# A change to a kernel

A Trainium2 kernel in raw Bass. Each change is traced through the code before it is run; then its result is given, and at the end why.

## The inputs

From the reference program:

~~~python
D_MODEL = 1024
BATCH = 1
SEQ = 512
DEPTH = 1
D_CONV = D_MODEL
CONV_A_WIDTH = 31
D_RNN = 1536
N_RNN_HEADS = 16
RNN_HEAD_DIM = D_RNN // N_RNN_HEADS
CONV_B_WIDTH = 4
LRU_C = 8.0
D_FF = 4 * D_MODEL
EPS = 1e-6
SPLITS = (D_CONV, D_CONV, D_RNN, D_RNN, D_MODEL, D_MODEL)
D_IN = sum(SPLITS)
DEPTH_2 = 2
N_A_LAYERS = DEPTH_2 // 2
N_B_LAYERS = DEPTH_2 - N_A_LAYERS
HGRN_EXPAND = 128
HGRN_HEADS = D_MODEL // HGRN_EXPAND
HGRN_DK = HGRN_EXPAND
HGRN_DV = D_MODEL // HGRN_HEADS
HGRN_CHUNK = 64
MLA_HEADS = 16
MLA_NOPE = 128
MLA_ROPE = 64
MLA_V = 128
MLA_Q_LORA = 256
MLA_KV_LORA = 256
ROPE_THETA = 10000.0
QBLOCK = 128
D_FF_2 = 4 * D_MODEL
_drawn_inputs = setup_inputs
def setup_inputs(seed=0):
    out = dict(first_inputs(seed))
    for name, value in second_inputs(seed + 1).items():
        if name != "x":
            out[name + "_2"] = value
    return out
def setup_inputs(seed=0):
    import zlib
    import numpy as np
    out = dict(_drawn_inputs(seed))
    spreads = {}
    factors = {'g_mix': 4.281,
     'conv_a_b': 2.858,
     'ln_g': 5.279,
     'ln_b': 6.024,
     'b_rg_a': 8.0,
     'b_rg_x': 8.0,
     'g_mlp': 2.754,
     'hgrn_norm_2': 3.411,
     'hgrn_g_norm_2': 4.615,
     'mla_norm_2': 8.0,
     'mla_q_norm_2': 8.0,
     'kv_in_norm_2': 8.0,
     'kv_norm_2': 8.0,
     'final_norm_2': 8.806,
     'mlp_norm_2': 3.877}
    for name, (base, spread) in spreads.items():
        noise = np.random.default_rng([zlib.crc32(name.encode()), seed]).standard_normal(out[name].shape)
        drawn = base * np.exp(spread * noise) if base else spread * noise
        out[name] = __import__('jax').numpy.asarray(drawn.astype(out[name].dtype))
    for name, factor in factors.items():
        out[name] = (out[name] * factor).astype(out[name].dtype)
    return out
~~~

## The kernel

This version passes the check below. Parts that the changes do not touch are left out, as marked.

~~~python
from contextlib import ExitStack
import numpy as np
import concourse.bass as bass
from concourse import mybir
P = 128
T = 512
TB = T // P
D = 1024
KD = D // P
D_RNN = 1536
RT = D_RNN // P
TAPS_A = 31
TAPS_B = 4
HEADS_H = 8
HEADS_M = 16
# ... lines 16 to 46 left out
FIRST = {}
_at = 0
for _name, _n in CHUNKS:
    FIRST[_name] = _at
    _at += _n
N_CHUNKS = _at
MASK_COLUMNS = len(LEVELS) * 64 + P
BAND = [(0, 0), (1, 0), (0, 1), (1, 1), (2, 1), (1, 2), (2, 2)]
def build_program(nc, a, out):
    ctx = ExitStack()
    with ctx:
        top = [nc.sbuf_base + (-nc.sbuf_base) % 32]
        def place(name, shape, dt, at=None):
# ... lines 60 to 73 left out
        tmp, a_tmp = place("tmp", [P, 4, T], F32)
        rst, a_rst = place("rst", [P, 2, T], F32)
        X, _ = place("X", [P, KD, T], F32)
        XH, a_xh = place("XH", [P, KD, T], F32R)
        XL, _ = place("XL", [P, KD, T], F32R)
        S = top[0]
        TILE = T * 4
        x_tm, _ = place("x_tm", [P, TB, D], F32, S)
        CO, _ = place("CO", [P, KD, T], F32, S)
        LR, _ = place("LR", [P, 6, T], F32, S)
        MH, _ = place("MH", [P, KD, T], F32R, S)
        V, _ = place("V", [P, RT, T], F32, S + 8 * TILE)
        VGH, _ = place("VGH", [P, RT, T], F32R, S + 8 * TILE)
        G, _ = place("G", [P, RT, T], F32, S + 20 * TILE)
        VGL, _ = place("VGL", [P, RT, T], F32R, S + 20 * TILE)
        XBR_MORE = RT * 4 * 4
        XBR, _ = place("XBR", [P, RT, 4 + T], F32, S + 20 * TILE)
        SBG, _ = place("SBG", [P, KD, T], F32, S + 32 * TILE + XBR_MORE)
        ML, _ = place("ML", [P, KD, T], F32R, S + 32 * TILE + XBR_MORE)
        GA, _ = place("GA", [P, KD, T], F32, S + 40 * TILE + XBR_MORE)
        M, _ = place("M", [P, KD, T], F32, S + 40 * TILE + XBR_MORE)
        PAD = TAPS_A - 1
        UP, _ = place("UP", [P, 2, PAD + T], F32, a_tmp + 2 * TILE)
        VH, _ = place("VH", [P, 3, T], F32R, a_tmp)
        VL, _ = place("VL", [P, 3, T], F32R, a_tmp + 3 * TILE)
        assert a_rst == a_tmp + 4 * TILE
        at_end = S + 48 * TILE + XBR_MORE
        FH, _ = place("FH", [P, KD, T], F32R, S)
        FL, _ = place("FL", [P, KD, T], F32R, S + KD * TILE)
        base = S
        OH, _ = place("OH", [P, KD, T], F32R, base)
        OL, _ = place("OL", [P, KD, T], F32R, base + 8 * TILE)
# ... lines 106 to 119 left out
        HR, HZ, HQ, HK, HF, HGATE, HVF, HV, HE, HP, HQD, HKD, HEB, HSG, reset, HKT, HS, masks = made
        AH, _ = place("AH", [P, HEADS_M, T], F32R, a_xh)
        AL, _ = place("AL", [P, HEADS_M, T], F32R, S)
        base = S + 16 * TILE
        KN, _ = place("KN", [P, 4, T], F32, base)
        QN, _ = place("QN", [P, 4, T], F32, base + 4 * TILE)
        VT, _ = place("VT", [P, TB, 512], F32, base + 8 * TILE)
        TRIANGLE = TB * (TB + 1) // 2 * P
        PM, _ = place("PM", [P, 2, TRIANGLE], F32, base + 12 * TILE)
        PT, _ = place("PT", [P, TRIANGLE], F32, base + 17 * TILE)
        QR, _ = place("QR", [P, 4, T], F32, base + 20 * TILE)
        KR, _ = place("KR", [P, T], F32, base + 24 * TILE)
# ... lines 132 to 135 left out
        CKH, _ = place("CKH", [P, 2, T], F32R, base + 28 * TILE)
        CKL, _ = place("CKL", [P, 2, T], F32R, base + 30 * TILE)
        CQH, _ = place("CQH", [P, 2, T], F32R, a_tmp)
        CQL, _ = place("CQL", [P, 2, T], F32R, a_tmp + 2 * TILE)
        CQ, _ = place("CQ", [P, 8, T], F32, S + 8 * TILE)
        CK, _ = place("CK", [P, 8, T], F32, S)
        XH2, _ = place("XH2", [P, KD, T], F32R, base)
        XL2, _ = place("XL2", [P, KD, T], F32R, base + 8 * TILE)
# ... lines 144 to 146 left out
        ps = ctx.enter_context(nc.psum_tensor("ps", [P, 8, T], F32))
# ... lines 148 to 150 left out
        halves = sem("halves")
# ... lines 152 to 159 left out
        def s_(name):
            if name not in S_:
                S_[name] = sem(name)
            return S_[name]
# ... lines 164 to 171 left out
        def att(name, value):
            return s_(taken_over[name][0]), value + taken_over[name][1]
# ... lines 174 to 193 left out
        def sig(n, what):
            return s_(kind_of[n] + "_" + what)
        def at(n, what, value):
            stages = kinds[kind_of[n]]
            return sig(n, what), value + sum(signals(m, what) for m in stages[:stages.index(n)])
        def half_at(c, j=1):
            return 2 * c + (5 + j)
        def col(name, k=0, n=1):
            return vec[:, COLUMN[name] + k:COLUMN[name] + k + n]
# ... lines 203 to 214 left out
        class Count:
# ... lines 216 to 221 left out
            def wait(self, value=None):
                self.eng.wait_ge(self.sem, self.at if value is None else value)
        def inverse_act(act, n, width, dst=None):
            act.activation(rst[:, 0], ps[:, 7], ACT.Ln, bias=col("eps"), scale=1.0 / width).then_inc(sig(n, "ln"), 1)
            act.wait_ge(*at(n, "ln", 1))
            act.activation(rst[:, 1] if dst is None else dst, rst[:, 0], ACT.Exp, scale=-0.5)\
                .then_inc(sig(n, "inv"), 1)
        def norm_act(act, n, ready, split=True, first=None):
            for k in range(KD):
                act.wait_ge(*ready(k))
                if k >= 4:
                    act.wait_ge(*at(n, "mean", k - 3))
                act.activation(tmp[:, k % 4], X[:, k], ACT.Square).then_inc(sig(n, "sq"), 1)
            if first is not None:
# ... lines 236 to 238 left out
            if split:
                for k in range(KD):
                    act.wait_ge(*at(n, "t", k + 1))
                    act.activation(XH[:, k], tmp[:, 2 + k % 2], ACT.Copy).then_inc(sig(n, "hi"), 1)
        def norm_pe(pe, n):
            for k in range(KD):
                pe.wait_ge(*at(n, "sq", k + 1))
                pe.matmul(ps[:, 7], ones[:], tmp[:, k % 4], start=k == 0, stop=k == KD - 1)\
                    .then_inc(sig(n, "mean"), 1)
        def norm_dve(dve, n, gain, off=0, split=True, invert=True):
            if invert:
                dve.wait_ge(*at(n, "inv", 1))
            for k in range(KD + 1):
                if k < KD:
                    if split and k >= 2:
                        dve.wait_ge(*at(n, "lo", k - 1))
                    dve.scalar_tensor_tensor(tmp[:, 2 + k % 2] if split else X[:, k], X[:, k],
                                             col(gain, off + k), rst[:, 1], ALU.mult, ALU.mult)\
                        .then_inc(sig(n, "t"), 1)
                if split and k >= 1:
# ... lines 259 to 294 stand in the diff
        block = ctx.enter_context(nc.Block())
        @block.sync
        def _(sp):
            sp.dma_start(ident[:], a["ident"]).then_inc(ident_in, 16)
            for h in range(2):
                cols = slice(h * 512, h * 512 + 512)
                sp.dma_start(x_tm[:, :, cols], a["x"][:, :, cols].rearrange("b (t p) d -> p (b t) d", p=P)).then_inc(x_in[h], 16)
            sp.dma_start(vec[:], a["vectors"]).then_inc(consts_in, 16)
# ... lines 303 to 305 left out
            def load8(c, s, w, col0, row0=0, waited=False):
# ... lines 307 to 309 left out
                for h in range(2):
                    sp.dma_start(v[:, 4 * h:4 * h + 4],
                                 w[bass.ds(row0 + 512 * h, 512), bass.ds(col0, 256)]
                                 .rearrange("(k p) n -> p k n", p=P)).then_inc(raw_in[s], 16)
            def load1(c, s, w, col0, kt):
                slot_free(c)
                v = raw[:, s, 0:kt * P].rearrange("p (k n) -> p k n", k=kt)
                for h in range(2):
                    sp.dma_start(v[:, h * kt // 2:(h + 1) * kt // 2],
                                 w[h * kt * P // 2:(h + 1) * kt * P // 2, bass.ds(col0, P)]
# ... lines 320 to 335 left out
            with sp.Fori(0, 4) as i:
# ... lines 337 to 357 left out
                sp.sem_inc(raw_in[0], 32)
                slot_free(2 * i + c + 1)
                sp.sem_inc(s_("slot_seen"), 1)
# ... lines 361 to 448 left out
        def _(act):
            def split_hi(c, s):
                act.wait_ge(raw_in[s], 16 * (c - s) + 32)
                act.wait_ge(halves, 2 * c + 2)
                act.activation(w_hi[:, s], raw[:, s], ACT.Copy).then_inc(hi_done, 1)
# ... lines 454 to 474 left out
            with act.Fori(0, 4) as i:
                for j in range(4):
                    act.wait_ge(halves, half_at(2 * i + c + j // 2, j % 2))
# ... lines 478 to 485 left out
            def gelu_act(g):
                for j in range(3):
# ... lines 488 to 490 left out
                    act.activation(ps[:, 4 + j], G[:, 3 * g + j], ACT.Square).then_inc(s_("gb_zz"), 1)
# ... lines 492 to 500 left out
            act.activation(rst[:, 1], ps[:, 7], ACT.Copy, scale=1.0 / D).then_inc(s_("mu_done"), 1)
            for k in range(KD):
# ... lines 503 to 505 left out
                act.activation(tmp[:, k % 4], CO[:, k], ACT.Square).then_inc(s_("xc_sq"), 1)
            c = FIRST["sa"]
            act.wait_ge(s_("u_done"), KD)
            for i in range(2):
                for j in range(4):
                    act.wait_ge(halves, half_at(2 * i + c + j // 2, j % 2))
# ... lines 512 to 518 left out
                if i == 0:
# ... lines 520 to 523 left out
                    act.activation(rst[:, 1], rst[:, 0], ACT.Exp, scale=-0.5).then_inc(s_("ln_inv"), 1)
                    for k in range(KD):
# ... lines 526 to 528 left out
                        act.activation(tmp[:, k % 4], CO[:, k], ACT.Sigmoid, bias=col("ln_b", k)).then_inc(s_("ln_sg"), 1)
            act.wait_ge(halves, half_at(c + 3))
            for k in range(KD):
                act.wait_ge(s_("ln_u"), k + 1)
                act.activation(XH[:, k], CO[:, k], ACT.Copy).then_inc(s_("uh_done"), 1)
# ... lines 534 to 536 left out
            with act.Fori(0, 4) as i:
                act.wait_ge(halves, half_at(2 * i + c))
# ... lines 539 to 545 left out
                split_hi(2 * i + c + 2, 0)
                for j in range(3):
                    act.wait_ge(s_("lru_r"), 3 * i + j + 1)
                    act.wait_ge(s_("lru_iv"), 3 * i + j + 1)
                    act.activation(LR[:, 3 + j], LR[:, j], ACT.Tanh, scale=small[:, bass.ds(3 * i + 60 + j, 1)])\
                        .then_inc(s_("lru_t"), 1)
                for j in range(3):
                    act.wait_ge(s_("lru_t"), 3 * i + j + 1)
                    act.activation(LR[:, j], LR[:, j], ACT.Exp, scale=small[:, bass.ds(3 * i + 24 + j, 1)])\
                        .then_inc(s_("lru_e"), 1)
                for j in range(3):
                    act.activation(LR[:, 3 + j], LR[:, 3 + j], ACT.Sqrt, scale=-1.0).then_inc(s_("lru_s"), 1)
                split_hi(2 * i + c + 3, 1)
            c = FIRST["bo"]
            with act.Fori(0, 2) as i:
                for j in range(4):
                    act.wait_ge(s_("m_done"), 4 * i + j + 5)
# ... lines 563 to 577 stand in the diff
                            act.activation(FH[:, bass.ds(4 * i + j, 1)], tmp[:, j % 2:j % 2 + 1], ACT.Square)\
# ... lines 579 to 603 stand in the diff
                act.wait_ge(s_("f_sums"), n + 1)
                act.activation(rst[:, n], ps[:, 7] if n == 0 else rst[:, 1], ACT.Ln, bias=col("eps"), scale=1.0 / D)\
                    .then_inc(s_("f_ln"), 1)
                act.wait_ge(s_("f_ln"), n + 1)
                act.activation(rst[:, n], rst[:, n], ACT.Exp, scale=-0.5).then_inc(s_("f_r"), 1)
            c = FIRST["hg"]
            def gates_act(h, before=True):
                act.wait_ge(s_("h_q0"), h + 1)
                act.activation(HSG[:, 0], HZ[:], ACT.Sigmoid).then_inc(s_("hq_sg"), 1)
                act.wait_ge(s_("h_f0"), h + 1)
                act.activation(HF[:], HF[:], ACT.Sigmoid).then_inc(s_("hf_sg"), 1)
                split_hi(2 * h + c + 2, 0)
# ... lines 616 to 618 left out
            def decays_act(h, n):
# ... lines 620 to 628 left out
                split_hi(2 * h + c + 3, 1)
            def values_act(h, n):
                act.wait_ge(s_("h_vt"), h + 1)
                act.activation(HV[:, n].rearrange("p b v -> p (b v)"), ps[:, 3], ACT.Copy).then_inc(s_("h_v"), 1)
            def head_act(h, n, more=True):
# ... lines 634 to 637 left out
                act.activation(HKT[:].rearrange("p b d -> p (b d)"), ps[:, 7, 0:384], ACT.Copy).then_inc(s_("h_kt_c"), 1)
# ... lines 639 to 641 left out
                act.activation(tmp[:, 0], ps[:, 6], ACT.Square).then_inc(s_("h_sq"), 1)
# ... lines 643 to 645 left out
                act.activation(rst[:, 0], ps[:, 7], ACT.Ln, bias=col("eps"), scale=1.0 / P).then_inc(s_("h_ms"), 1)
                act.wait_ge(s_("h_ms"), h + 2)
                act.activation(rst[:, 1], rst[:, 0], ACT.Exp, scale=-0.5).then_inc(s_("h_inv"), 1)
                act.wait_ge(s_("h_t2"), h + 1)
                act.activation(OH[:, bass.ds(h, 1)], tmp[:, 1:2], ACT.Copy).then_inc(s_("oh_done"), 1)
            act.sem_inc(s_("h_ms"), 1)
            gates_act(0)
            decays_act(0, 0)
            values_act(0, 0)
            with act.Fori(0, HEADS_H // 2 - 1) as i:
                for n in range(2):
# ... lines 657 to 678 stand in the diff
                    act.activation(W[:, 4 + k], W[:, k], ACT.Square).then_inc(sig(n, "sq"), 1)
            def small_rest(n, W, hi):
                act.wait_ge(*at(n, "mean", 1))
                inverse_act(act, n, LORA, W[:, 6])
                for k in range(2):
                    act.wait_ge(*at(n, "t", k + 1))
                    act.activation(hi[:, k], W[:, 2 + k], ACT.Copy).then_inc(sig(n, "hi"), 1)
            small_squares("cq", CQ)
            split_hi(c + 4, 0)
            small_rest("cq", CQ, CQH)
            small_squares("ckv", CK)
            split_hi(c + 5, 1)
            small_rest("ckv", CK, CKH)
            c = FIRST["att"]
            act.sem_inc(att("a_exp", 0)[0], 4)
            act.sem_inc(att("a_ptc", 0)[0], 2)
            with act.Fori(0, 4) as i:
                for h in range(4):
                    act.wait_ge(halves, half_at(2 * i + c, 0))
                    act.activation(QN[:, h], ps[:, h], ACT.Copy).then_inc(att("qn_done", 0)[0], 1)
                for h in range(2):
                    act.wait_ge(halves, half_at(2 * i + c, 1))
                    act.activation(QR[:, 2 + h], ps[:, 4 + h], ACT.Copy).then_inc(att("qr_raw", 0)[0], 1)
                split_hi(2 * i + c + 2, 0)
                for h in range(4):
                    act.wait_ge(halves, half_at(2 * i + c + 1, 0))
                    act.activation(KN[:, h], ps[:, h], ACT.Copy).then_inc(att("kn_done", 0)[0], 1)
                for b in range(TB):
                    act.wait_ge(halves, half_at(2 * i + c + 1, 1))
                    act.activation(VT[:, b], ps[:, 4 + b], ACT.Copy).then_inc(att("vt_done", 0)[0], 1)
                split_hi(2 * i + c + 3, 1)
                def exps(h):
                    for b in range(TB):
                        act.wait_ge(*att("a_nmax", 16 * i + 4 * h + b + 1))
                        act.wait_ge(*att("a_pt", 16 * i + 4 * h + b + 1))
                        act.activation(PM[:, h % 2, rows(b)], ps[:, b, 0:(b + 1) * P], ACT.Exp,
                                       bias=small[:, 100 + b:101 + b], scale=SCALE,
                                       accum_out=small[:, 104 + b:105 + b]).then_inc(att("a_exp", 0)[0], 1)
                def turned(h):
                    for b in range(TB):
                        act.wait_ge(*att("a_pt", 16 * i + 4 * h + b + 9))
                        act.wait_ge(*att("a_pv", 4 * i + h + 1))
                        act.activation(PT[:, rows(b)], ps[:, 4 + b % 2, 0:(b + 1) * P], ACT.Copy).then_inc(att("a_ptc", 0)[0], 1)
                def out_hi(h):
                    act.wait_ge(*att("a_pv", 4 * i + h + 2))
                    act.activation(AH[:, bass.ds(4 * i + h, 1)], ps[:, 6:7], ACT.Copy).then_inc(att("ah_done", 0)[0], 1)
                exps(0)
                for h in range(4):
                    if h < 3:
# ... lines 728 to 744 stand in the diff
            act.wait_ge(s_("y_inv"), 1)
            act.activation(small[:, 100:104], small[:, 96:100], ACT.Exp, scale=-0.5).then_inc(s_("y_inv"), 1)
            act.wait_ge(s_("y_inv"), 2)
            for n in range(0, 2 * TB, 2):
                act.wait_ge(s_("y_turned"), n + 1)
                act.activation(y_half(n), ps[:, Y_BANKS[n]], ACT.Copy, scale=small[:, 100 + n % TB:101 + n % TB])\
                    .then_inc(s_("y_act"), 1)
        @block.vector
        def _(dve):
# ... lines 754 to 759 left out
            lam.put(dve.tensor_scalar(nl, col("lam", 0, 12), -1.0, None, ALU.mult))
            lam.wait()
            lam.put(dve.tensor_tensor(ab, nl, col("lam", 0, 12), ALU.max))
# ... lines 763 to 765 left out
            lc.put(dve.tensor_scalar(sm, e, 2.0, None, ALU.add))
# ... lines 767 to 774 left out
            for n in range(15, 1, -2):
                lc.wait()
                lc.put(dve.scalar_tensor_tensor(rr, rr, 1.0 / n, sm, ALU.add, ALU.mult))
            lc.wait()
            lc.put(dve.scalar_tensor_tensor(rr, rr, 1.0, zz, ALU.add, ALU.mult))
            lc.put(dve.tensor_scalar(nl, nl, 0.0, -4.0, ALU.max, ALU.mult))
            lc.wait()
            dve.scalar_tensor_tensor(ch, rr, -8.0, nl, ALU.mult, ALU.add).then_inc(s_("ch_done"), 1)
            dve.wait_ge(s_("ch_done"), 1)
            dve.tensor_scalar(e, ch, 2.0, None, ALU.mult).then_inc(s_("ch_done"), 1)
            dve.wait_ge(*at("n_mix", "lo", KD))
# ... lines 786 to 789 left out
            def conv_a(i):
# ... lines 791 to 795 left out
                for tap in range(TAPS_A):
                    for n in range(2):
# ... lines 798 to 801 left out
                        if tap == 0:
                            dve.wait_ge(s_("u_done"), 2 * i + n + 1)
                            dve.tensor_scalar(acc, src, w, dcol("conv_a_b", 2 * i + n), ALU.mult, ALU.add).then_inc(cs, 1)
                        elif tap == 1:
                            dve.tensor_scalar(acc, src, w, None, ALU.mult).then_inc(cs, 1)
                        else:
                            dve.wait_ge(cs, base + 2 * (tap - 2) + n + 1)
                            dve.scalar_tensor_tensor(dst, src, w, acc, ALU.mult, ALU.add).then_inc(cs, 1)
                for n in range(2):
                    t = bass.ds(2 * i + n, 1)
                    dve.wait_ge(cs, base + 2 * (TAPS_A - 1) + n + 1)
                    dve.tensor_tensor(CO[:, t], ps[:, 4 + n:5 + n], tmp[:, n:n + 1], ALU.add).then_inc(cs, 1)
# ... lines 814 to 816 left out
            for i in range(3):
                for k in range(TAPS_B):
                    for j in range(4):
# ... lines 820 to 825 left out
                        if k == 0:
# ... lines 827 to 829 left out
                            dve.tensor_scalar(acc, src, w, col("conv_b_b", t), ALU.mult, ALU.add).then_inc(part, 1)
# ... lines 831 to 852 left out
            for k in range(KD):
                dve.tensor_tensor(CO[:, k], CO[:, k], rst[:, 1], ALU.subtract).then_inc(s_("xc_done"), 1)
# ... lines 855 to 871 left out
            def gate_input(i):
                for j in range(3):
                    dve.tensor_scalar(VH[:, j:j + 1], V[:, bass.ds(3 * i + j, 1)], 1.0, None, ALU.mult).then_inc(s_("vh_done"), 1)
                for j in range(3):
                    dve.wait_ge(s_("vh_done"), 3 * i + j + 1)
                    dve.tensor_tensor(VL[:, j:j + 1], V[:, bass.ds(3 * i + j, 1)], VH[:, j:j + 1].bitcast(F32),
                                      ALU.subtract).then_inc(s_("vl_done"), 1)
            dve.sem_inc(s_("lru_done"), 3)
            dve.sem_inc(s_("ma_done"), 2)
            dve.wait_ge(s_("ln_u"), KD)
            gate_input(0)
            for k in range(KD):
                dve.wait_ge(s_("uh_done"), k + 1)
                dve.tensor_tensor(XL[:, k], CO[:, k], XH[:, k].bitcast(F32), ALU.subtract).then_inc(s_("ul_done"), 1)
            def group(i, last=False):
                tiles = [(j, bass.ds(3 * i + j, 1), 3 * i + j + 1) for j in range(3)]
                dve.wait_ge(halves, half_at(2 * i + c))
# ... lines 889 to 894 left out
                for j in range(2):
                    dve.wait_ge(halves, half_at(2 * i + c + 1, j))
                    m = M[:, bass.ds(2 * i + j, 1)]
                    dve.tensor_tensor(m, m, ps[:, 6 + j:7 + j], ALU.mult).then_inc(s_("ma_done"), 1)
                for j, t, n in tiles:
                    dve.wait_ge(s_("lru_e"), n)
                    dve.wait_ge(s_("lru_s"), n)
                    dve.scalar_tensor_tensor(LR[:, 3 + j], LR[:, j], 1.0, LR[:, 3 + j], ALU.add, ALU.mult)\
# ... lines 903 to 910 left out
                for j, t, n in tiles:
                    dve.wait_ge(s_("lru_b"), n)
                    v = V[:, t].rearrange("p a t -> p (a t)")
                    dve.tensor_tensor_scan(v, LR[:, j], v, 0.0, ALU.mult, ALU.add).then_inc(s_("lru_done"), 1)
# ... lines 915 to 920 left out
                for j, t, n in tiles:
                    dve.wait_ge(s_("vg_hi"), n)
                    dve.tensor_tensor(VGL[:, t], G[:, t], VGH[:, t].bitcast(F32), ALU.subtract).then_inc(s_("vg_lo"), 1)
# ... lines 924 to 927 left out
            dve.sem_inc(s_("m_done"), 4)
            dve.sem_inc(s_("yb_evac"), 4)
            c = FIRST["bo"]
            with dve.Fori(0, 2) as i:
                for j in range(4):
                    t = bass.ds(4 * i + j, 1)
                    dve.wait_ge(halves, half_at(4 * i + c + j))
                    dve.tensor_tensor(SBG[:, t], ps[:, BO_BANKS[j]:BO_BANKS[j] + 1], SBG[:, t], ALU.mult)\
                        .then_inc(s_("yb_evac"), 1)
                    dve.wait_ge(s_("yb_evac"), 4 * i + j + 5)
# ... lines 938 to 955 stand in the diff
                            t, t2 = tmp[:, j % 2:j % 2 + 1], tmp[:, 2 + j % 2:3 + j % 2]
                            dve.wait_ge(halves, half_at(8 * q + 2 * i + c + j // 2, j % 2))
                            dve.wait_ge(*at(n, "fl", f + 3))
                            dve.scalar_tensor_tensor(t, ps[:, j:j + 1], 0.0, rst[:, 1:2], ALU.max, ALU.mult)\
                                .then_inc(sig(n, "t"), 1)
                            dve.wait_ge(*at(n, "t", f + 5))
                            dve.tensor_tensor(t2, t, t, ALU.mult).then_inc(sig(n, "sq"), 1)
                            dve.wait_ge(*at(n, "sq", f + 1))
# ... lines 964 to 1001 stand in the diff
                            mk[:, 0:7 * 64].rearrange("p (l c t) -> p l c t", l=7, c=1).to_broadcast([P, 7, TB, 64]))\
                .then_inc(s_("h_ready"), 1)
            dve.tensor_copy(masks[:, 7 * 256:9 * 256].rearrange("p (c t) -> p c t", c=TB),
                            mk[:, 7 * 64:MASK_COLUMNS].rearrange("p (c t) -> p c t", c=1).to_broadcast([P, TB, P]))\
                .then_inc(s_("h_ready"), 1)
            dve.wait_ge(s_("lb_done"), 1)
            dve.tensor_scalar(small[:, 112:120], small[:, 88:96], -1.0, 1.0, ALU.mult, ALU.add).then_inc(s_("h_ready"), 1)
            fr = chain
            dve.wait_ge(s_("f_r"), 1)
            dve.wait_ge(s_("f_mm"), 2)
            fr.put(dve.tensor_tensor(rst[:, 1], ps[:, 6], rst[:, 0], ALU.mult))
            fr.wait()
            dve.tensor_tensor(rst[:, 1], rst[:, 1], rst[:, 0], ALU.mult).then_inc(s_("f_sums"), 1)
            dve.wait_ge(s_("f_r"), 2)
            fr.put(dve.tensor_tensor(HR[:], rst[:, 0], rst[:, 1], ALU.mult))
            fr.wait()
            dve.wait_ge(s_("h_ready"), 4)
            c = FIRST["hg"]
            def gates_dve(h):
                dve.wait_ge(halves, half_at(2 * h + c, 1))
                dve.tensor_tensor(HZ[:], ps[:, 0], HR[:], ALU.mult).then_inc(s_("h_q0"), 1)
                dve.tensor_tensor(HF[:], ps[:, 1], HR[:], ALU.mult).then_inc(s_("h_f0"), 1)
            def levels_dve(h):
                for l in range(len(LEVELS) + 1):
# ... lines 1026 to 1028 left out
                    dve.sem_inc(s_("h_g_seen"), 1)
                    if l == 0:
                        dve.copy_predicated(HP[:], masks[:, 7 * 256:9 * 256], ps[:, 6]).then_inc(s_("h_g_free"), 1)
                    else:
                        m = LEVELS[l - 1]
                        dve.copy_predicated(
                            HP[:].rearrange("p (g u t) -> p g u t", u=2, t=m)[:, :, 1],
                            masks[:, (l - 1) * 256:l * 256].rearrange("p (g t) -> p g t", t=m),
                            ps[:, 4 + (l - 1) % 2, 0:256].rearrange("p (g t) -> p g t", t=m)).then_inc(s_("h_g_free"), 1)
            def decays_dve(h, n):
# ... lines 1039 to 1042 left out
                dve.tensor_scalar(HF[:], HF[:], small[:, bass.ds(h + 112, 1)], small[:, bass.ds(h + 88, 1)],
                                  ALU.mult, ALU.add).then_inc(hc, 1)
                dve.wait_ge(hc, 2 * h + 1)
                dve.tensor_scalar(HK[:], HF[:], -1.0, 1.0, ALU.mult, ALU.add).then_inc(hc, 1)
# ... lines 1047 to 1050 left out
                dve.tensor_tensor_scan(b, reset[:], b, 0.0, ALU.mult, ALU.add).then_inc(s_("h_scan"), 1)
# ... lines 1052 to 1056 left out
                for l, m in enumerate(LEVELS):
# ... lines 1058 to 1060 left out
                    dve.tensor_tensor(ev[:, :, 0], ref, bv[:, :, 0], ALU.subtract).then_inc(s_("h_arg"), 1)
                    dve.tensor_tensor(ev[:, :, 1], bv[:, :, 1], ref, ALU.subtract).then_inc(s_("h_arg"), 1)
            def rest_dve(h, n):
                dve.wait_ge(halves, half_at(2 * h + c + 1, 1))
# ... lines 1065 to 1079 left out
            def head_dve(h, n, more=True):
# ... lines 1081 to 1089 left out
                for b_ in range(3):
                    st = ps[:, 7, b_ * P:(b_ + 1) * P]
                    if b_ == 0:
                        dve.tensor_copy(HS[:, 0], st).then_inc(s_("h_s"), 1)
                    else:
                        dve.wait_ge(s_("h_s"), 3 * h + b_)
                        dve.scalar_tensor_tensor(HS[:, b_], HS[:, b_ - 1], HEB[:, n, b_ * P + P - 1:b_ * P + P], st,
                                                 ALU.mult, ALU.add).then_inc(s_("h_s"), 1)
# ... lines 1098 to 1100 left out
                dve.scalar_tensor_tensor(tmp[:, 1], ps[:, 6], col("hgrn_g_norm_2"), rst[:, 1], ALU.mult, ALU.mult)\
                    .then_inc(s_("h_t1"), 1)
                dve.wait_ge(s_("h_t1"), h + 2)
                dve.tensor_tensor(tmp[:, 1], tmp[:, 1], HGATE[:, n], ALU.mult).then_inc(s_("h_t2"), 1)
                dve.wait_ge(s_("oh_done"), h + 1)
                dve.tensor_tensor(OL[:, bass.ds(h, 1)], tmp[:, 1:2], OH[:, bass.ds(h, 1)].bitcast(F32), ALU.subtract)\
                    .then_inc(s_("ho_done"), 1)
            dve.sem_inc(s_("h_t1"), 1)
            gates_dve(0)
            decays_dve(0, 0)
            rest_dve(0, 0)
            decayed_dve(0, 0)
            chain.at += KD
            for k in range(KD):
                dve.scalar_tensor_tensor(X[:, k], X[:, k], col("g_final", k), rst[:, 0], ALU.mult, ALU.mult)\
                    .then_inc(chain.sem, 1)
            with dve.Fori(0, HEADS_H // 2 - 1) as i:
                for n in range(2):
# ... lines 1119 to 1130 stand in the diff
                for k in range(2):
                    dve.wait_ge(halves, ready[k])
                    dve.tensor_tensor(W[:, k], ps[:, bank + k], rst[:, 1], ALU.mult).then_inc(sig(n, "c"), 1)
            def small_norm_dve(n, W, gain, hi, lo):
                dve.wait_ge(*at(n, "inv", 1))
                for k in range(2):
                    dve.scalar_tensor_tensor(W[:, 2 + k], W[:, k], col(gain, k), W[:, 6], ALU.mult, ALU.mult)\
                        .then_inc(sig(n, "t"), 1)
                for k in range(2):
                    dve.wait_ge(*at(n, "hi", k + 1))
                    dve.tensor_tensor(lo[:, k], W[:, 2 + k], hi[:, k].bitcast(F32), ALU.subtract).then_inc(sig(n, "lo"), 1)
            small_copy("cq", CQ, 4, [half_at(c), half_at(c + 1)])
            small_copy("ckv", CK, 0, [half_at(c + 2, 0), half_at(c + 2, 1)])
            small_norm_dve("cq", CQ, "mla_q_norm_2", CQH, CQL)
            dve.wait_ge(halves, half_at(c + 3))
            dve.tensor_tensor(QR[:, 2], ps[:, 2], rst[:, 1], ALU.mult).then_inc(s_("kr_raw"), 1)
# ... lines 1147 to 1153 left out
            kc.put(dve.tensor_tensor(KR[:], KR[:], CK[:, 7], ALU.add))
            kc.wait()
            small_norm_dve("ckv", CK, "kv_norm_2", CKH, CKL)
            dve.wait_ge(*at("ckv", "lo", 2))
            dve.wait_ge(*at("cq", "lo", 2))
            dve.sem_inc(att("al_done", 0)[0], 1)
            with dve.Fori(0, 4) as i:
                for h in range(2):
                    dve.wait_ge(*att("qr_raw", 2 * i + h + 1))
                    dve.wait_ge(*att("qr_swap", 2 * i + h + 1))
                    dve.tensor_tensor(rst[:, 0], ps[:, 6 + h], sin_t[:], ALU.mult).then_inc(att("qr_a", 0)[0], 1)
                    dve.tensor_tensor(QR[:, h], QR[:, 2 + h], cos_t[:], ALU.mult).then_inc(att("qr_a", 0)[0], 1)
                    dve.wait_ge(*att("qr_a", 4 * i + 2 * h + 2))
                    dve.tensor_tensor(QR[:, h], QR[:, h], rst[:, 0], ALU.add).then_inc(att("qr_done", 0)[0], 1)
                    dve.wait_ge(*att("qr_done", 2 * i + h + 1))
                def row_max(h):
                    for b in range(TB):
# ... lines 1171 to 1173 left out
                        dve.tensor_tensor(dg, dg, neg_t[:], ALU.add).then_inc(att("a_mask", 0)[0], 1)
# ... lines 1175 to 1186 left out
                        dve.tensor_scalar(PM[:, h % 2, rows(b)], PM[:, h % 2, rows(b)], small[:, 108 + b:109 + b], None,
                                          ALU.mult).then_inc(att("a_pm", 0)[0], 1)
                row_max(0)
                scale_rows(0)
                for h in range(4):
                    if h < 3:
                        row_max(h + 1)
                        scale_rows(h + 1)
# ... lines 1195 to 1209 stand in the diff
                dve.tensor_scalar(y_half(n), ps[:, Y_BANKS[n]], small[:, 100 + n % TB:101 + n % TB], None, ALU.mult)\
                    .then_inc(s_("y_dve"), 1)
        @block.tensor
        def _(pe):
            pe.sem_inc(halves, 4)
            pe.wait_ge(ident_in, 16)
            for k in range(KD):
                pe.wait_ge(x_in[k // 4], 16)
# ... lines 1218 to 1222 left out
            def product(dst, his, los, xh, xl, start=True, stop=True):
                n = len(his)
                for k in range(n):
                    pe.matmul(dst, his[k], xh[k], start=start and k == 0, stop=False)
                    pe.matmul(dst, his[k], xl[k], start=False, stop=False)
                    mm = pe.matmul(dst, los[k], xh[k], start=False, stop=stop and k == n - 1)
                return mm
            def product_x(dst, his, los, xh, xl, start=True, stop=True):
                n = len(his)
                for k in range(n):
                    pe.matmul(dst, xh[k], his[k], start=start and k == 0, stop=False)
                    pe.matmul(dst, xh[k], los[k], start=False, stop=False)
                    mm = pe.matmul(dst, xl[k], his[k], start=False, stop=stop and k == n - 1)
# ... lines 1236 to 1240 left out
            def half8(s, n, bank, xh, xl):
                product(ps[:, bank], w8(w_hi, s, n), w8(w_lo, s, n), tiles(xh), tiles(xl)).then_inc(halves, 1)
            def pair(s, bank, xh, xl, ready=None):
                h = [w8(w_hi, s, n) for n in range(2)]
                l = [w8(w_lo, s, n) for n in range(2)]
                for k in range(KD):
                    if ready is not None:
                        pe.wait_ge(*ready(k))
                    for n in range(2):
# ... lines 1250 to 1253 left out
                        if k == KD - 1:
                            mm.then_inc(halves, 1)
# ... lines 1256 to 1278 left out
            for i in range(2):
# ... lines 1280 to 1284 left out
                if i == 0:
                    pe.wait_ge(s_("xc_add"), KD - 1)
                    pe.matmul(ps[:, 7], ones[:], rst[:, 0], start=True, stop=True).then_inc(s_("var_mm"), 1)
# ... lines 1288 to 1325 left out
            def mlp_pe(n, xh, xl):
                c = FIRST[n]
                def up(q, i, first=False):
                    for j in range(2):
                        chunk_in(8 * q + 2 * i + c + j)
                        pe.wait_ge(*at(n, "dn", 8 * q + 2 * j + 2))
                        pe.wait_ge(*at(n, "t", 8 * q + 4 * i + 2 * j + 2))
                        if first and j == 0:
                            pair(0, 0, xh, xl, lambda k: at("n_" + n, "lo", k + 1))
                            squares_pe(pe, "n_" + n)
                        else:
                            half8(j, 0, 2 * j, xh, xl)
                            half8(j, 1, 2 * j + 1, xh, xl)
# ... lines 1339 to 1447 left out
            one_tile(c, 0, 4, XH, XL, lambda k: at("n_mla", "lo", k + 1))
# ... lines 1449 to 1604 left out
~~~

## The check

Each version is built for the chip and then run in the instruction-level simulator with its race detector on. The run must end, and the outputs must be finite and agree with the reference within bounds. A version can fail by a data race, a semaphore race, a deadlock, NaN or inf, wrong values, a read of memory that it has not written, or a refusal by the build. The simulator fills memory that was never written with NaN and refuses most reads of bytes that still belong to an earlier tile. The race detector takes semaphore waits and drains, with what follows from them, as order. Queue order serves between TensorE's matmuls and transposes, except in the row-tile case below; on another engine it does not order a compute instruction's write after an earlier compute instruction's read, whatever the distance. It also counts as data races, when nothing orders them, two engines on one PSUM bank and 32-partition quadrant, reads included; two matmuls from different row tiles of one tiling mode into one bank and quadrant; and two Pool instructions in which different Q7 cores both read or both write the same 16 partitions, the cores being counted from each operand's start partition. A wait on an engine's compute instruction covers its earlier compute instructions. Most reads of SBUF or PSUM bytes last written under another tensor's name are refused, padding included.

## Change 1, to the kernel above

~~~diff
--- before.py
+++ after.py
@@ -259,36 +259,28 @@
                     dve.wait_ge(*at(n, "hi", k))
                     dve.tensor_tensor(XL[:, k - 1], tmp[:, 2 + (k - 1) % 2], XH[:, k - 1].bitcast(F32),
                                       ALU.subtract).then_inc(sig(n, "lo"), 1)
-        def scaled_act(act, n, ready, gain, off=0, xh=XH, split=None):
-            for k in range(KD):
-                if k == KD - 2 and split is not None:
-                    split()
-                act.wait_ge(*ready(k))
-                act.activation(xh[:, k], X[:, k], ACT.Copy, scale=col(gain, off + k)).then_inc(sig(n, "hi"), 1)
-        def squares_act(act, n, inverse=True):
-            for k in range(KD):
-                if k >= 4:
-                    act.wait_ge(*at(n, "add", k - 4 + (k == 4)))
-                act.activation(tmp[:, k % 4], X[:, k], ACT.Square).then_inc(sig(n, "sq"), 1)
-            if inverse:
-                rest_act(act, n)
+        def scaled_act(act, n, k, ready, gain, off=0, xh=XH):
+            act.wait_ge(*ready)
+            act.activation(xh[:, k], X[:, k], ACT.Copy, scale=col(gain, off + k)).then_inc(sig(n, "hi"), 1)
+        def square_act(act, n, k):
+            if k >= 4:
+                act.wait_ge(*at(n, "add", k - 4 + (k == 4)))
+            act.activation(tmp[:, k % 4], X[:, k], ACT.Square).then_inc(sig(n, "sq"), 1)
         def rest_act(act, n):
             act.wait_ge(*at(n, "mean", 1))
             inverse_act(act, n, D)
-        def scaled_dve(dve, n, gain, off=0, xh=XH, xl=XL):
-            for k in range(KD):
-                dve.wait_ge(*at(n, "hi", k + 1))
-                dve.scalar_tensor_tensor(xl[:, k], X[:, k], col(gain, off + k), xh[:, k].bitcast(F32), ALU.mult,
-                                         ALU.subtract).then_inc(sig(n, "lo"), 1)
-        def squares_dve(dve, n, inverse=True):
-            for k in range(1, KD):
-                dve.wait_ge(*at(n, "sq", k + 1))
-                if k >= 2:
-                    dve.wait_ge(*at(n, "add", k - 1))
-                dve.tensor_tensor(rst[:, 0], rst[:, 0] if k >= 2 else tmp[:, 0], tmp[:, k % 4], ALU.add)\
-                    .then_inc(sig(n, "add"), 1)
-            if inverse:
-                dve.wait_ge(*at(n, "inv", 1))
+        def scaled_dve(dve, n, k, gain, off=0, xh=XH, xl=XL):
+            dve.wait_ge(*at(n, "hi", k + 1))
+            dve.scalar_tensor_tensor(xl[:, k], X[:, k], col(gain, off + k), xh[:, k].bitcast(F32), ALU.mult,
+                                     ALU.subtract).then_inc(sig(n, "lo"), 1)
+        def square_dve(dve, n, k):
+            if k == 0:
+                return
+            dve.wait_ge(*at(n, "sq", k + 1))
+            if k >= 2:
+                dve.wait_ge(*at(n, "add", k - 1))
+            dve.tensor_tensor(rst[:, 0], rst[:, 0] if k >= 2 else tmp[:, 0], tmp[:, k % 4], ALU.add)\
+                .then_inc(sig(n, "add"), 1)
         def squares_pe(pe, n):
             pe.wait_ge(*at(n, "add", KD - 1))
             pe.matmul(ps[:, 7], ones[:], rst[:, 0], start=True, stop=True).then_inc(sig(n, "mean"), 1)
@@ -563,15 +555,17 @@
                     act.activation(MH[:, bass.ds(4 * i + j, 1)], M[:, bass.ds(4 * i + j, 1)], ACT.Copy)\
                         .then_inc(s_("mh_done"), 1)
                     split_hi(4 * i + c + j + 2, j % 2)
-            def ahead(c, n):
-                with act.Fori(0, n - 1) as i:
-                    for s in range(2):
-                        split_hi(2 * i + c + s + 2, s)
-                split_hi(c + 2 * n, 0)
-            ahead(FIRST["wo"], 2)
-            def mlp_act(n):
+            def sum_act(st, chunks, n, gain, off=0, xh=XH):
+                per = KD // chunks
+                for k in range(KD):
+                    if k % per == 0:
+                        split_hi(FIRST[st] + k // per + 2, k // per % 2)
+                    scaled_act(act, n, k, at(st, "x", k + 5), gain, off, xh)
+                    square_act(act, n, k)
+                rest_act(act, n)
+            def mlp_act(n, after):
                 c = FIRST[n]
-                with act.Fori(0, 4) as q:
+                def up(q):
                     with act.Fori(0, 2) as i:
                         for j in range(4):
                             act.wait_ge(*at(n, "t", 8 * q + 4 * i + j + 5))
@@ -579,25 +573,29 @@
                                 .then_inc(sig(n, "fh"), 1)
                             if j % 2:
                                 split_hi(8 * q + 2 * i + c + j // 2 + 2, j // 2)
+                with act.Fori(0, 3) as q:
+                    up(q)
                     with act.Fori(0, 2) as i:
                         for s in range(2):
                             split_hi(8 * q + 2 * i + c + 6 + s, s)
-            scaled_act(act, "n_mlp0", lambda k: at("wo", "x", k + 5), "g_mlp",
-                       split=lambda: split_hi(FIRST["wo"] + 5, 1))
-            squares_act(act, "n_mlp0")
+                up(3)
+                for k in range(KD):
+                    if k % 2 == 0 and c + 30 + k // 2 < N_CHUNKS:
+                        split_hi(c + 30 + k // 2, k // 2 % 2)
+                    after(k)
+            sum_act("wo", 4, "n_mlp0", "g_mlp")
             act.dma_start(HE[:, 0:2].rearrange("p l t -> p (l t)")[:, 0:MASK_COLUMNS], a["level_masks"])\
                 .then_inc(consts_in, 16)
             act.dma_start(reset[:], a["reset"]).then_inc(consts_in, 16)
-            mlp_act("mlp0")
-            act.wait_ge(s_("f_gain"), 1)
-            for k in range(KD):
+            act.wait_ge(s_("f_gain"), 2)
+            def after_mlp0(k):
                 act.wait_ge(*at("mlp0", "dn", 28 + k + 1))
                 act.activation(XH[:, k], X[:, k], ACT.Copy, scale=small[:, 48 + k:49 + k]).then_inc(sig("n_hg", "hi"), 1)
-            for k in range(KD):
                 if k >= 2:
                     act.wait_ge(s_("f_add"), max(2 * k - 4, 2))
                 act.activation(tmp[:, k % 2], X[:, k], ACT.Square).then_inc(s_("f_sq"), 1)
                 act.activation(tmp[:, 2 + k % 2], X[:, k], ACT.Square, scale=col("g_final", k)).then_inc(s_("f_sq"), 1)
+            mlp_act("mlp0", after_mlp0)
             act.wait_ge(s_("f_gain"), 2)
             act.activation(small[:, 88:96], small[:, 80:88], ACT.Sigmoid).then_inc(s_("lb_done"), 1)
             for n in range(2):
@@ -657,22 +655,21 @@
                     head_act(2 * i + n, n)
             head_act(6, 0)
             head_act(7, 1, more=False)
-            ahead(FIRST["hwo"], 2)
-            scaled_act(act, "n_mlp1", lambda k: at("hwo", "x", k + 5), "mlp_norm_2",
-                       split=lambda: split_hi(FIRST["hwo"] + 5, 1))
-            squares_act(act, "n_mlp1")
+            sum_act("hwo", 4, "n_mlp1", "mlp_norm_2")
             act.dma_start(cos_t[:], a["cos"]).then_inc(consts_in, 16)
             act.dma_start(sin_t[:], a["sin"]).then_inc(consts_in, 16)
             act.dma_start(swap_t[:], a["swap"]).then_inc(consts_in, 16)
             act.dma_start(neg_t[:], a["neg"]).then_inc(consts_in, 16)
-            mlp_act("mlp1")
+            def after_mlp1(k):
+                scaled_act(act, "n_mla", k, at("mlp1", "dn", 28 + k + 1), "mla_norm_2")
+                square_act(act, "n_kv", k)
+            mlp_act("mlp1", after_mlp1)
             c = FIRST["kvq"]
-            scaled_act(act, "n_mla", lambda k: at("mlp1", "dn", 28 + k + 1), "mla_norm_2")
-            squares_act(act, "n_kv", inverse=False)
+            for k in range(KD):
+                scaled_act(act, "n_kv", k, at("mlp1", "dn", 28 + k + 1), "kv_in_norm_2", 0, XH2)
             split_hi(c + 2, 0)
-            scaled_act(act, "n_kv", lambda k: at("mlp1", "dn", 28 + k + 1), "kv_in_norm_2", 0, XH2)
+            rest_act(act, "n_kv")
             split_hi(c + 3, 1)
-            rest_act(act, "n_kv")
             def small_squares(n, W):
                 for k in range(2):
                     act.wait_ge(*at(n, "c", k + 1))
@@ -728,17 +725,14 @@
                         exps(h + 1)
                     turned(h)
                     out_hi(h)
-            ahead(FIRST["mwo"], 4)
-            scaled_act(act, "n_mlp2", lambda k: at("mwo", "x", k + 5), "mlp_norm_2", 8, XH2,
-                       split=lambda: split_hi(FIRST["mwo"] + 9, 1))
-            squares_act(act, "n_mlp2")
-            mlp_act("mlp2")
-            for k in range(KD):
+            sum_act("mwo", 8, "n_mlp2", "mlp_norm_2", 8, XH2)
+            def after_mlp2(k):
                 act.wait_ge(*at("mlp2", "dn", 28 + k + 1))
                 if k >= 4:
                     act.wait_ge(s_("y_add"), max(k - 4, 1))
                 act.activation(tmp[:, k % 4], X[:, k], ACT.Square).then_inc(s_("y_sq"), 1)
                 act.activation(X[:, k], X[:, k], ACT.Copy, scale=col("final_norm_2", k)).then_inc(s_("y_gain"), 1)
+            mlp_act("mlp2", after_mlp2)
             act.wait_ge(s_("y_mean"), 1)
             act.activation(small[:, 96:100], ps[:, 7, 0:TB], ACT.Ln, bias=col("eps"), scale=1.0 / D)\
                 .then_inc(s_("y_inv"), 1)
@@ -938,18 +932,22 @@
                     dve.tensor_tensor(M[:, t], M[:, t], SBG[:, t], ALU.add).then_inc(s_("m_done"), 1)
                     dve.wait_ge(s_("mh_done"), 4 * i + j + 1)
                     dve.tensor_tensor(ML[:, t], M[:, t], MH[:, t].bitcast(F32), ALU.subtract).then_inc(s_("ml_done"), 1)
-            def residual(n, c, per, banks_free):
+            def residual(n, c, per, banks_free, m, after):
                 xs = sig(n, "x")
                 dve.wait_ge(*banks_free)
                 dve.sem_inc(xs, 4)
-                with dve.Fori(0, 2) as i:
-                    for j in range(4):
-                        dve.wait_ge(halves, half_at(2 * i + c + j // 2, j % 2) if per == 2 else half_at(4 * i + c + j))
-                        dve.tensor_tensor(X[:, bass.ds(4 * i + j, 1)], X[:, bass.ds(4 * i + j, 1)], ps[:, j:j + 1], ALU.add)\
-                            .then_inc(xs, 1)
-            def mlp_dve(n):
+                for k in range(KD):
+                    dve.wait_ge(halves, half_at(c + k // 2, k % 2) if per == 2 else half_at(c + k))
+                    dve.tensor_tensor(X[:, k], X[:, k], ps[:, k % 4], ALU.add).then_inc(xs, 1)
+                    if k:
+                        after(k - 1)
+                    if k in (5, 7):
+                        dve.wait_ge(*at(n, "x", k + 5))
+                        dve.sem_inc(sig(m, "dn"), 2)
+                after(KD - 1)
+            def mlp_dve(n, after):
                 c = FIRST[n]
-                with dve.Fori(0, 4) as q:
+                def up(q):
                     with dve.Fori(0, 2) as i:
                         for j in range(4):
                             f = 8 * q + 4 * i + j
@@ -964,38 +962,49 @@
                             dve.wait_ge(*at(n, "fh", f + 1))
                             dve.tensor_tensor(FL[:, bass.ds(4 * i + j, 1)], t2, FH[:, bass.ds(4 * i + j, 1)].bitcast(F32),
                                               ALU.subtract).then_inc(sig(n, "fl"), 1)
+                with dve.Fori(0, 3) as q:
+                    up(q)
                     with dve.Fori(0, 2) as i:
                         for j in range(4):
                             dve.wait_ge(halves, half_at(8 * q + 2 * i + c + 4 + j // 2, j % 2))
                             dve.tensor_tensor(X[:, bass.ds(4 * i + j, 1)], X[:, bass.ds(4 * i + j, 1)], ps[:, j:j + 1],
                                               ALU.add).then_inc(sig(n, "dn"), 1)
-            def scaled(n, gain, off=0, xh=XH, xl=XL):
+                up(3)
+                for k in range(KD):
+                    dve.wait_ge(halves, half_at(c + 28 + k // 2, k % 2))
+                    dve.tensor_tensor(X[:, k], X[:, k], ps[:, k % 4], ALU.add).then_inc(sig(n, "dn"), 1)
+                    if k:
+                        after(k - 1)
+                after(KD - 1)
+            def sum_scaled(st, per, banks_free, n, gain, off=0, xh=XH, xl=XL):
                 m = n[2:]
                 dve.sem_inc(sig(m, "fl"), 4)
-                dve.sem_inc(sig(m, "dn"), 4)
                 dve.sem_inc(sig(m, "t"), 4)
-                scaled_dve(dve, n, gain, off, xh, xl)
-                squares_dve(dve, n)
-            residual("wo", FIRST["wo"], 2, (s_("yb_evac"), 4 + KD))
-            scaled("n_mlp0", "g_mlp")
-            mlp_dve("mlp0")
+                def after(k):
+                    scaled_dve(dve, n, k, gain, off, xh, xl)
+                    square_dve(dve, n, k)
+                residual(st, FIRST[st], per, banks_free, m, after)
+                dve.wait_ge(*at(n, "inv", 1))
+            sum_scaled("wo", 2, (s_("yb_evac"), 4 + KD), "n_mlp0", "g_mlp")
             dve.tensor_tensor(small[:, 48:56], col("g_final", 0, 8), col("hgrn_norm_2", 0, 8), ALU.mult)\
                 .then_inc(s_("f_gain"), 1)
             dve.tensor_tensor(small[:, 80:88], col("hgrn_lb_logits_2", 0, 8), col("hgrn_lb_logits_2", 8, 8), ALU.subtract)\
                 .then_inc(s_("f_gain"), 1)
-            dve.memset(HP[:], 0.0).then_inc(s_("h_ready"), 1)
-            dve.wait_ge(s_("f_gain"), 1)
-            for k in range(KD):
+            def after_mlp0(k):
                 dve.wait_ge(*at("n_hg", "hi", k + 1))
                 dve.scalar_tensor_tensor(XL[:, k], X[:, k], small[:, 48 + k:49 + k], XH[:, k].bitcast(F32), ALU.mult,
                                          ALU.subtract).then_inc(sig("n_hg", "lo"), 1)
-            for k in range(1, KD):
+                if k == 0:
+                    return
                 for n, acc in enumerate((HZ, HF)):
                     dve.wait_ge(s_("f_sq"), 2 * k + n + 1)
                     if k >= 2:
                         dve.wait_ge(s_("f_add"), 2 * (k - 2) + n + 1)
                     dve.tensor_tensor(acc[:], acc[:] if k >= 2 else tmp[:, 2 * n], tmp[:, 2 * n + k % 2], ALU.add)\
                         .then_inc(s_("f_add"), 1)
+            dve.wait_ge(s_("f_gain"), 1)
+            mlp_dve("mlp0", after_mlp0)
+            dve.memset(HP[:], 0.0).then_inc(s_("h_ready"), 1)
             dve.wait_ge(consts_in, 32 + 32)
             mk = HE[:, 0:2].rearrange("p l t -> p (l t)")
             dve.tensor_copy(masks[:, 0:7 * 256].rearrange("p (l c t) -> p l c t", l=7, c=TB),
@@ -1119,12 +1128,13 @@
                     head_dve(2 * i + n, n)
             head_dve(6, 0)
             head_dve(7, 1, more=False)
-            residual("hwo", FIRST["hwo"], 2, (s_("ho_done"), HEADS_H))
-            scaled("n_mlp1", "mlp_norm_2")
-            mlp_dve("mlp1")
-            scaled_dve(dve, "n_mla", "mla_norm_2")
-            squares_dve(dve, "n_kv", inverse=False)
-            scaled_dve(dve, "n_kv", "kv_in_norm_2", 0, XH2, XL2)
+            sum_scaled("hwo", 2, (s_("ho_done"), HEADS_H), "n_mlp1", "mlp_norm_2")
+            def after_mlp1(k):
+                scaled_dve(dve, "n_mla", k, "mla_norm_2")
+                square_dve(dve, "n_kv", k)
+            mlp_dve("mlp1", after_mlp1)
+            for k in range(KD):
+                scaled_dve(dve, "n_kv", k, "kv_in_norm_2", 0, XH2, XL2)
             dve.wait_ge(*at("n_kv", "inv", 1))
             c = FIRST["kvq"]
             def small_copy(n, W, bank, ready):
@@ -1195,15 +1205,16 @@
                     dve.wait_ge(*att("ah_done", 4 * i + h + 1))
                     dve.tensor_tensor(AL[:, bass.ds(4 * i + h, 1)], ps[:, 6:7], AH[:, bass.ds(4 * i + h, 1)].bitcast(F32),
                                       ALU.subtract).then_inc(att("al_done", 0)[0], 1)
-            residual("mwo", FIRST["mwo"], 1, att("al_done", 1 + HEADS_M))
-            scaled("n_mlp2", "mlp_norm_2", 8, XH2, XL2)
-            mlp_dve("mlp2")
-            for k in range(1, KD):
+            sum_scaled("mwo", 1, att("al_done", 1 + HEADS_M), "n_mlp2", "mlp_norm_2", 8, XH2, XL2)
+            def after_mlp2(k):
+                if k == 0:
+                    return
                 dve.wait_ge(s_("y_sq"), k + 1)
                 if k >= 2:
                     dve.wait_ge(s_("y_add"), k - 1)
                 dve.tensor_tensor(rst[:, 0], rst[:, 0] if k >= 2 else tmp[:, 0], tmp[:, k % 4], ALU.add)\
                     .then_inc(s_("y_add"), 1)
+            mlp_dve("mlp2", after_mlp2)
             dve.wait_ge(s_("y_inv"), 2)
             for n in range(1, 2 * TB, 2):
                 dve.wait_ge(s_("y_turned"), n + 1)
~~~

### Trace

1. Hunks in order.
- H1: `scaled_act`, `square_act`, `scaled_dve`, `square_dve` become per-k helpers with the same waits (`hi`, `lo`, `sq`, `add`; tmp, rst[:, 0], xh, xl).
- H2: ACT `ahead` is replaced by `sum_act`, which interleaves `split_hi`, scaled copy and square; `mlp_act` gains `after`.
- H3: ACT peels q=3 (`up(3)`, splits c+30..c+33, `after(k)`); the `f_gain` wait moves before mlp0 and becomes 2; `after_mlp0` writes XH, tmp.
- H4: ACT hwo, `after_mlp1` (XH, tmp), n_kv copies into XH2, `rest_act` moved before `split_hi(c + 3, 1)`.
- H5: ACT mwo with 8 chunks, `after_mlp2` (tmp, X in place).
- H6: DVE `residual` unrolled, `after(k - 1)` interleaved; the `dn` head start of 4 becomes two increments of 2 at k=5, 7.
- H7: DVE peels q=3; `sum_scaled`; `small[:, 48:56]`, `small[:, 80:88]` move before mlp0; `after_mlp0` writes XL, HZ, HF; the HP memset follows mlp0.
- H8, H9: DVE hwo/mlp1/n_kv and mwo/mlp2 use the new helpers.

2. Split sequence. Old wo: `ahead(c, 2)` gave c+2, c+3, c+4, then c+5. New, per=2: k=0,2,4,6 give c+2..c+5, slots 0,1,0,1. For mwo, per=1: c+2..c+9, slots k%2, as old (c+2..c+7, c+8, c+9). In the MLP, q=3 old gave c+30..c+33, slots 0,1,0,1; new gives `c + 30 + k // 2`, slot `k // 2 % 2`, identical. The guard `< N_CHUNKS` can only drop chunks past the end, in mlp2. Whether SP still posts pad increments or loads there is left out; unconsumed increments there would block no engine.

3. Can `split_hi` inside `sum_act` deadlock? `split_hi(c+2)` waits `halves >= 2(c+2)+2 = 2c+6 = half_at(c, 1)`, chunk c finished. It precedes `scaled_act` k=0, which needs x >= 5, that is `half_at(c, 0)`. At k=2, `split_hi(c+3)` needs chunk c+1 finished, which needs split c+1 from the earlier stage. DVE reaches add k=2 after `after(0)`, needing hi 1, which ACT has given. At k=6, `split_hi(c+5)` needs chunk c+3 (split at k=2, banks 2,3 freed by adds k=2,3, both reached with only hi 1..2 and sq 2). The w_lo split and its engine are left out. On the printed lines there is no cycle.

4. `dn` head start. PE `up(0, 0)` waits `dn >= 2` for j=0 (banks 0,1) and `dn >= 4` for j=1 (banks 2,3). DVE at k=5 waits x >= 10 (4 + adds 0..5), so adds 4,5 have read banks 0,1; at k=7 x >= 12 covers banks 2,3. The total stays 4, so `28 + k + 1` still marks last-quarter add k. The bare `sem_inc` of 2 at k=7 follows the one at k=5 on one sequencer, and the waits at 2 and 4 map to one increment each. The first engine `dn` increment needs PE, which passed both waits. Closed by those two waits.

5. Square chain, `sum_act`. ACT square k=4 into tmp[0] waits add 1 (DVE k=1 read tmp[0], tmp[1]); k=5 waits add 1; k=6 add 2; k=7 add 3. DVE `after(1)` needs hi 2, sq 2, both earlier on ACT. X[k] is read by the square after `scaled_act` waited x >= k+5. DVE `scaled_dve` k waits hi k+1, which follows that same wait. Consistent.

6. New early writes, xh in `sum_act` and xl in `sum_scaled`: xh[:, 0] is now written once add 0 is done, while PE still runs later chunks of the projection. What do those read? For wo: MH at S and ML in SBG, not XH/XL. For hwo: OH, OL at S. For mwo: AH lies on `a_xh` (XH and XL, 16 tiles) and AL on S..S+16 tiles; the targets are XH2, XL2 at S+16..S+32 tiles, disjoint from both. XH2 and XL2 overlay KN, QN, VT and part of PM; the write follows PE's mwo chunk 0, which comes after all attention matmuls in PE order, and DVE's `al_done >= 1 + HEADS_M` wait. tmp holds CQH/CQL, read only by PE in attention, covered likewise. No overlap with a live operand.

7. tmp and rst in `sum_act("hwo")`. tmp[1] was last read by the DVE `OL` subtract, signalling `ho_done` 8, which `residual` waits before any x increment. rst[:, 0] was last read by ACT Exp (`h_inv`), consumed by DVE before `h_t1`. Ordered.

8. MLP tail, tmp reuse. `after_mlp*(0)` on ACT waits dn >= 29 and writes tmp[0] (and tmp[2] for mlp0). Last readers in `up(3)`: DVE squares of t and `FL` subtracts reading t2, ACT FH squares. dn 29 comes from DVE add k=0, a later DVE instruction, and a wait on it covers the earlier DVE ones; the ACT FH reads are covered by DVE's `fh` waits before FL. Closed by the dn wait.

9. XH/XL in the MLP tail. PE last read them in `up(3, 1)`; add k=0 waited `half_at(c+28, 0)`, a later matmul. Down products still read FH, FL at S..S+16 tiles, which XH and XL do not touch. The n_kv writes to XH2 stay after the loop.

10. HZ, HF in `after_mlp0`. DVE now writes them at `after(1)`, after add k=2, while PE may still run chunks c+29..c+31 on FH and FL. Do they overlap? FH = S..S+8, FL = S+8..S+16 tiles; OH and OL, placed with `base = S`, occupy exactly those ranges, and `gates_dve` writes HZ, HF while OH, OL tiles of earlier heads stay live. So HZ and HF lie outside OH/OL and hence outside FH/FL. The placement lines are left out. The HP memset stays after add k=7.

11. `f_add` counts. ACT k=2 waits 2 (both k=1 adds read tmp[0..3]); k=3 waits 2; k=4 waits 4 (k=2 adds); k=7 waits 10 (k=5 adds). DVE `after(1)` needs f_sq 3, 4 from ACT k=1, which needs dn 30, given before `after(0)`. No cycle.

12. `f_gain`. Both `f_gain` instructions precede mlp0 on DVE; ACT waits 2 after the two DMA issues, DVE waits 1 for its own read. Were `small[:, 48:56]` and `[80:88]` in use? LRU scales read columns 24..35 and 60..71; the printed lines show no user of 48..55 or 80..87. The lam scratch columns are left out; that work ends long before, at `ch_done`.

13. `after_mlp2`. ACT rescales X[k] in place after its square, with waits as in the old loop; DVE add k+1 touches another tile. y_add waits: k=4,5 need 1, k=7 needs 3, reachable.

14. `rest_act("n_kv")` now precedes `split_hi(c + 3, 1)`. It needs PE's mean matmul into ps[7]. Split c+3 itself needs chunk c+1 finished, and in the old order squares' adds were already available; the PE position of `squares_pe` is left out. A cycle arises only if PE placed it after chunk c+3. This is the one open point.

15. Weighing. No printed line shows a fault. The riskiest new accesses are the early tmp writes and HZ/HF accumulation during the last down products, closed by `at(..., "dn", 28 + k + 1)` and the OH/OL layout, and the PSUM bank hand-over closed by the x waits at k=5, 7. A deadlock at step 14 remains possible but unsupported. The forecast is a pass.

Verdict before the run: it passes the check (chance of passing: 72 in 100).

### Result

The version passed the check. It also gave the right result on a Trainium2 chip.

## Why change 1 passed

A near version failed with a data race:

~~~text
PsumBankConflict: PSUM bank conflict (core 0): PE WRITE(ps) and the earlier DVE READ(ps) both use PSUM bank 0, partitions 0-31, and nothing orders them: the earlier instruction is DVE instruction #585 and engine PE is only synchronized with DVE instructions through #584.
Prior Instruction I-4945 : DVE TensorTensor wait:S[halves]>=97 out=[dt.float32@X_58_set+2048:[[4096, 128], [1, 512]]] in=[dt.float32@X_58_set+2048:[[4096, 128], [1, 512]], dt.float32@ps_set:[[4096, 128], [1, 512]]] op=AluOpType.add  update:S[sum_x]++1
[cut]
~~~

From that version to this one:

~~~diff
--- before.py
+++ after.py
@@ -940,8 +940,9 @@
                     dve.wait_ge(halves, half_at(c + k // 2, k % 2) if per == 2 else half_at(c + k))
                     dve.tensor_tensor(X[:, k], X[:, k], ps[:, k % 4], ALU.add).then_inc(xs, 1)
-                    if k in (5, 7):
-                        dve.sem_inc(sig(m, "dn"), 2)
                     if k:
                         after(k - 1)
+                    if k in (5, 7):
+                        dve.wait_ge(*at(n, "x", k + 5))
+                        dve.sem_inc(sig(m, "dn"), 2)
                 after(KD - 1)
             def mlp_dve(n, after):
~~~

The riskiest place is the hand-over of PSUM banks 0 to 3 from `residual` to the first `up` of the next MLP. PE writes banks 0, 1 after `dn` reaches 2 and banks 2, 3 after it reaches 4; both counts now come from `dve.sem_inc(sig(m, "dn"), 2)`.

The Trainium skill, "PSUM — Partial Sum Buffer", states that an increment from a sequencer-only instruction can fire once earlier instructions are dispatched, before they complete, and that two engines on one bank and quadrant collide. Between two engines the check takes only waits and drains as order.

The line `dve.wait_ge(*at(n, "x", k + 5))` supplies the order: at k=5 the value 10 is the head start of 4 plus six completed adds, covering the reads of banks 0 and 1 at k=4, 5; at k=7 the value 12 covers all eight.

The near version incremented directly after the add, without that wait. Its message names a PE write to `ps` and an earlier DVE add into `X`, with PE ordered only through DVE instruction #584, one short of #585. The `X` offset 2048 with row 4096 is tile 4, and `ps` is read at offset 0, so this is the k=4 add, which reads bank 0; the PE line is cut. The passing version also moves the increment behind `after(k - 1)`. At k=5 `after(4)` waits `hi` 5, which follows ACT's wait for `x` 9, so that move alone already orders the k=4 add, but not the k=5 add, on bank 1, which the new wait orders.

The trace in hindsight. Step 4 decided it: it tied PE's `dn` waits of 2 and 4 to the `x` waits of 10 and 12, the line that the near version lacked; it did not note that `after(4)` also orders the k=4 add.

Steps 2, 3, 7, 10, 12 and 14 rested on left-out lines, as did step 6 on PE's order of attention and mwo matmuls. The pass settles, for this run, the deadlock doubt about `rest_act` in step 14, the pad increments of step 2, the placement of HZ and HF in step 10 and the `small` columns of step 12.

To carry over. When a bare `sem_inc` is moved into a loop to release PSUM banks to TensorE, check that a wait that covers the last reader of those banks, or an explicit drain, stands before it, and count such a wait's value against the banks released.
